# A change to a kernel

A Trainium2 kernel in Tile for eight cores. Each change is traced through the code before it is run; then its result is given, and at the end why.

## The inputs

From the reference program:

~~~python
D_MODEL = 2048
BATCH = 1
SEQ = 256
DEPTH = 2
PLE_DIM = 256
EPS = 1e-6
QBLK = 128
NEG_INF = -1e30
BIG = 1e6
NSA_HEADS = 8
NSA_KV = 2
NSA_GROUP = NSA_HEADS // NSA_KV
NSA_HD = 128
CMP_STRIDE = 16
CMP_LEN = 2 * CMP_STRIDE
SEL_LEN = 64
SEL_TOPK = 16
WIN = 512
N_BRANCH = 3
DIFF_HEADS = 8
DIFF_QK = 64
DIFF_V = 2 * DIFF_QK
A_Q = NSA_HEADS * NSA_HD
A_KV = NSA_KV * NSA_HD
A_GATE = NSA_HEADS * N_BRANCH
B_QK = DIFF_HEADS * 2 * DIFF_QK
B_V = DIFF_HEADS * DIFF_V
ATTN_IN = A_Q + 6 * A_KV + A_GATE + 2 * B_QK + B_V
MIX_OUT = A_Q + B_V
LRU_W = D_MODEL
LRU_BLOCKS = 8
LRU_BW = LRU_W // LRU_BLOCKS
CONV_W = 4
LRU_C = 8.0
D_FF = -(-8 * D_MODEL // (3 * 256)) * 256
N_ATTN = (DEPTH + 1) // 2
N_REC = DEPTH // 2
kernel_name = "hybrid_nsa_diff_rglru_trunk"
~~~

The reference program's inputs, by name, type and shape, before any split over the cores:

~~~text
x: bfloat16 [1, 256, 2048]
p: bfloat16 [2, 1, 256, 256]
g_mix: bfloat16 [2, 2048]
g_ffn: bfloat16 [2, 2048]
g_ple: bfloat16 [2, 2048]
g_final: bfloat16 [2048]
w_in_attn: bfloat16 [1, 2048, 5656]
cmp_pe_k: bfloat16 [1, 32, 128]
cmp_w1_k: bfloat16 [1, 32, 128, 128]
cmp_w2_k: bfloat16 [1, 128, 128]
cmp_pe_v: bfloat16 [1, 32, 128]
cmp_w1_v: bfloat16 [1, 32, 128, 128]
cmp_w2_v: bfloat16 [1, 128, 128]
diff_lq1: bfloat16 [1, 64]
diff_lk1: bfloat16 [1, 64]
diff_lq2: bfloat16 [1, 64]
diff_lk2: bfloat16 [1, 64]
diff_subln: bfloat16 [1, 8, 128]
w_out_attn: bfloat16 [1, 2048, 2048]
w_in_rec: bfloat16 [1, 2048, 4096]
conv_w: bfloat16 [1, 4, 2048]
conv_b: bfloat16 [1, 2048]
lru_wa: bfloat16 [1, 8, 256, 256]
lru_ba: bfloat16 [1, 2048]
lru_wx: bfloat16 [1, 8, 256, 256]
lru_bx: bfloat16 [1, 2048]
lru_lambda: bfloat16 [1, 2048]
w_out_rec: bfloat16 [1, 2048, 2048]
w_ffn_gate: bfloat16 [2, 2048, 5632]
w_ffn_up: bfloat16 [2, 2048, 5632]
w_ffn_down: bfloat16 [2, 5632, 2048]
w_ple_proj: bfloat16 [2, 256, 2048]
w_ple_gate: bfloat16 [2, 2048, 2048]
~~~

## The kernel

This version passes the check below. Parts that the changes do not touch are left out, as marked.

~~~python
import concourse.bass as bass
from concourse import mybir
A8 = ("core_a", "core_b", "hbm")
BF = mybir.dt.bfloat16
HF = mybir.dt.float16
F32 = mybir.dt.float32
I32 = mybir.dt.int32
ACT = mybir.ActivationFunctionType
ALU = mybir.AluOpType
AX = mybir.AxisListType
RG = [list(range(8))]
EPS = 1e-6
# ... lines 13 to 39 left out
def kernel(tc, ins, outs):
    nc = tc.nc
    V, S, PE, GP, SY = nc.vector, nc.scalar, nc.tensor, nc.gpsimd, nc.sync
    import contextlib
    es = contextlib.ExitStack()
    with es:
        cst = es.enter_context(tc.sbuf_pool(name="cst", bufs=1))
        wk = es.enter_context(tc.sbuf_pool(name="wk", bufs=2))
# ... lines 48 to 50 left out
        def acc():
            return pacc.tile([128, 4, 128], F32, name="acc")
        def small():
            return psm.tile([128, 128], F32, name="small")
        def trp(n, dt=BF):
            return ptr.tile([128, 8, 128], dt, name="trp" if dt == BF else "trh", tag="trp")
        pid_s = SY.partition_id()
        pid_v = V.partition_id()
        grp_v = V.snap(pid_v // 4)
        identf = cst.tile([128, 128], F32, name="identf")
        GP.memset(identf[:], 0.0)
        GP.affine_select(out=identf[:], in_=identf[:], compare_op=ALU.not_equal, fill=1.0, base=0,
                         pattern=[[-1, 128]], channel_multiplier=1)
        ident = cst.tile([128, 128], BF, name="ident")
        V.tensor_copy(ident[:], identf[:])
        identh = cst.tile([128, 128], HF, name="identh")
        V.tensor_copy(identh[:], identf[:])
        onesf = cst.tile([128, 128], F32, name="onesf")
        V.memset(onesf[:], 1.0)
        onec = cst.tile([128, 1], BF, name="onec")
        V.memset(onec[:], 1.0 / 2048.0)
        cmask = cst.tile([128, 128], BF, name="cmask")
        GP.memset(cmask[:], 0.0)
        GP.affine_select(out=cmask[:], in_=cmask[:], compare_op=ALU.is_ge, fill=NEG, base=0,
                         pattern=[[-1, 128]], channel_multiplier=1)
        kneg = cst.tile([128, 2, 15], BF, name="kneg")
        kval = cst.tile([128, 2, 15], F32, name="kval")
        GP.memset(kneg[:], 0.0)
        GP.memset(kval[:], 1.0)
# ... lines 80 to 177 stand in the diff
        for h in range(2):
# ... lines 179 to 199 stand in the diff
        SS = [[cst.tile([128, 8, 1], F32, name=f"SS{h}{i}") for i in range(6)] for h in range(2)]
        gi = [0, 0]
        def nextbuf(h):
# ... lines 203 to 209 stand in the diff
            sem_i[0] += 1
            inc = cc.remote_dma_broadcast_einops(dst, src, remote_sem=s, repeat="R p f -> S p R f")
            cc.wait_inc(s, inc, acquire=[dst])
        def alltoall(dst, src):
            s = cc.sems[sem_i[0]]
            sem_i[0] += 1
            inc = cc.remote_dma_broadcast_einops(dst, src, remote_sem=s, rearrange="R p S f -> S p R f")
            cc.wait_inc(s, inc, acquire=[dst])
        for h in range(2):
            ps = acc()
            pv = ps[:].rearrange("p a b -> p (a b)")
            for k in range(16):
                PE.matmul(pv[:, 0:195], X1[h][:, k, :], wkvg[:, k, :], start=(k == 0), stop=(k == 15))
            kvs = wk.tile([128, 195], HF, name="kvs")
            S.copy(kvs[:], pv[:, 0:195])
            gather(KV[h][:], kvs[:])
        dq = [cst.tile([128, 128], HF, name=f"dq{h}") for h in range(2)]
# ... lines 227 to 289 stand in the diff
        KT = cst.tile([128, 2, 2, 128], HF, name="KT")
        gg = [cst.tile([128, 3], F32, name=f"gg{h}") for h in range(2)]
        for h in range(2):
            kvf = KV[h][:].rearrange("p r c -> p (r c)")
            tp = trp(4, HF)
            for u in range(4):
                PE.transpose(tp[:, u, :], kvf[:, u * 128:(u + 1) * 128], identh[:])
            V.tensor_copy(rawT[:, :, h * 128:(h + 1) * 128], tp[:, 0:4, :])
            V.tensor_copy(sel[h][:], kvf[:, 512:1536].rearrange("p (u x) -> p u x", u=4)[:, :, bass.ds(grp_v * 128, 128)])
            gt = wk.tile([128, 3], F32, name="gt")
            V.tensor_copy(gt[:], kvf[:, bass.ds(pid_v * 3 + 1536, 3)])
            S.activation(gt[:], gt[:], ACT.Tanh, scale=0.5)
            V.tensor_scalar(out=gg[h][:], in0=gt[:], scalar1=0.5, scalar2=0.5, op0=ALU.mult, op1=ALU.add)
            tp = trp(2, HF)
            for u in range(2):
                PE.transpose(tp[:, u, :], sel[h][:, 2 * u, :], identh[:])
            V.tensor_copy(KT[:, :, h, :], tp[:, 0:2, :])
        xsel = cst.tile([128, 2, 2, 15, 4], HF, name="xsel")
        for kv in range(2):
            src = rawT[:, 2 * kv:2 * kv + 2, bass.ds(pid_v * 4, 240)].rearrange("p g (n s) -> p g n s", s=16)[:, :, :, 0:4]
            pe = col[:, 45 + 4 * kv:49 + 4 * kv].unsqueeze(1).broadcast_to([128, 15, 4])
            for g in range(2):
                V.tensor_tensor(out=xsel[:, kv, g], in0=src[:, g], in1=pe, op=ALU.add)
        ps = small()
# ... lines 314 to 325 left out
        V.tensor_tensor(out=zt[:], in0=z[:], in1=z[:], op=ALU.mult)
        V.tensor_scalar(out=zt[:], in0=zt[:], scalar1=0.044715, scalar2=1.0, op0=ALU.mult, op1=ALU.add)
        V.tensor_tensor(out=zt[:], in0=zt[:], in1=z[:], op=ALU.mult)
        S.activation(zt[:], zt[:], ACT.Tanh, scale=0.7978845608028654)
        gz = cst.tile([128, 2, 15], HF, name="gz")
        V.scalar_tensor_tensor(out=gz[:], in0=zt[:], scalar=1.0, in1=z[:], op0=ALU.add, op1=ALU.mult)
# ... lines 332 to 334 left out
        ps = small()
        PE.matmul(ps[:, 0:15], w2[:, 0, :], gz[:, 0, :], start=True, stop=True)
        V.tensor_scalar(out=kcT[:], in0=ps[:, 0:15], scalar1=0.5, scalar2=None, op0=ALU.mult)
        ps = small()
        PE.matmul(ps[0:15, :], gz[:, 1, :], w2[:, 1, :], start=True, stop=True)
        V.tensor_scalar(out=vc[0:15, :], in0=ps[0:15, :], scalar1=0.5, scalar2=None, op0=ALU.mult)
        Pc = cst.tile([128, 2, 128], HF, name="Pc")
        GP.memset(Pc[:], 0.0)
        for h in range(2):
            nk = 128 * (h + 1)
            mx = wk.tile([128, 3], F32, name="mx3")
            sm = wk.tile([128, 3], F32, name="sm3")
            P = wk.tile([128, 2, 256], HF, name="P")
            for c in range(2):
# ... lines 349 to 353 left out
                pf = ps[:, 0:h + 1, :].rearrange("p a b -> p (a b)")
# ... lines 355 to 359 left out
            V.reduce_max(mx[:, 2:3], ps[:, 0:15], axis=AX.X)
            sc = wk.tile([128, 15], F32, name="sc")
            V.tensor_scalar(out=sc[:], in0=ps[:, 0:15], scalar1=mx[:, 2:3], scalar2=None, op0=ALU.subtract)
            S.activation(sc[:], sc[:], ACT.Exp, accum_out=sm[:, 2:3])
            rc = wk.tile([128, 3], F32, name="rc3")
            V.reciprocal(rc[:], sm[:])
            V.tensor_tensor(out=rc[:, 0:2], in0=rc[:, 0:2], in1=gg[h][:, 1:3], op=ALU.mult)
            V.tensor_tensor(out=rc[:, 2:3], in0=rc[:, 2:3], in1=gg[h][:, 0:1], op=ALU.mult)
            for c in range(2):
                V.tensor_scalar(out=P[:, c, 0:nk], in0=P[:, c, 0:nk], scalar1=rc[:, c:c + 1], scalar2=None, op0=ALU.mult)
            V.scalar_tensor_tensor(out=Pc[:, h, 0:15], in0=sc[:], scalar=rc[:, 2:3], in1=kval[:, h, :], op0=ALU.mult, op1=ALU.mult)
            tp = trp(5, HF)
            n = 0
            for c in range(2):
                for kt in range(h + 1):
                    PE.transpose(tp[:, n, :], P[:, c, kt * 128:(kt + 1) * 128], identh[:])
                    n += 1
            PE.transpose(tp[:, n, :], Pc[:, h, :], identh[:])
            PT = wk.tile([128, 5, 128], HF, name="PT5")
            V.tensor_copy(PT[:, 0:n + 1, :], tp[:, 0:n + 1, :])
            ps = acc()
            n = 0
            for c in range(2):
                for kt in range(h + 1):
                    PE.matmul(ps[:, 0, :], sel[kt][:, 2 * c + 1, :], PT[:, n, :], start=(n == 0), stop=False)
# ... lines 385 to 391 stand in the diff
            hg = wk.tile([128, 2, 128], BF, name="hg")
            V.tensor_scalar(out=hg[:, 0, :], in0=H[h][:, 0, :], scalar1=col[:, gcol:gcol + 1], scalar2=None, op0=ALU.mult)
            S.activation(hg[:, 1, :], H[h][:, 1, :], ACT.Copy, scale=col[:, gcol + 1:gcol + 2])
            if final:
                tp = trp(2)
                for j in range(2):
                    PE.transpose(tp[:, j, :], hg[:, j, :], ident[:])
                hn = wk.tile([128, 2, 128], BF, name="hn", tag="us")
                V.tensor_copy(hn[:], tp[:, 0:2, :])
                hg = hn
            gather(buf[:], hg[:].rearrange("p a b -> p (a b)"))
            sq = wk.tile([128, 2, 128], BF, name="sq")
            S.activation(sq[:], H[h][:], ACT.Square)
            ps = small()
# ... lines 406 to 420 stand in the diff
            rb = wk.tile([128, 128], F32, name=f"rb{h}")
            bcast(y[:, 0:1], rb[:])
            return rb
        def out_proj(h, w, buf, attn):
# ... lines 425 to 431 stand in the diff
                                  start=(n == 0), stop=(n == 15))
                        n += 1
            V.tensor_tensor(out=H[h][:], in0=H[h][:], in1=ps[:, 0:2, :], op=ALU.add)
        HID = [cst.tile([128, 6, 128], BF, name=f"HID{h}") for h in range(2)]
        for h in range(2):
# ... lines 437 to 442 stand in the diff
                    for j in range(2):
# ... lines 444 to 450 stand in the diff
                ps = acc()
                if t0 < 4:
                    nt = 2
                    for t in range(2):
                        mm(ps[:, t, :], (t0 + t) * 128, (t0 + t + 1) * 128, 0)
                    for t in range(2):
                        mm(ps[:, 2 + t, :], (t0 + t) * 128, (t0 + t + 1) * 128, 1)
                    gsl, usl = ps[:, 0:2, :], ps[:, 2:4, :]
                else:
                    nt = 1
                    mm(ps[:, 0, :], 512, 640, 0)
                    mm(ps[:, 1, :], 512, 640, 1)
                    mm(ps[:, 2, :], 640, 704, None)
# ... lines 464 to 480 stand in the diff
            for b in range(4):
                ps = acc()
# ... lines 483 to 489 stand in the diff
                    V.tensor_copy(dst, src)
                else:
                    S.copy(dst, src)
            alltoall(nextbuf(h)[:], snd[:])
        def ffn_sum(h):
            ps = acc()
            pv = ps[:, 0:2, :].rearrange("p a b -> p (a b)")
            for r in range(8):
                PE.matmul(pv, ident[:], G[h][gi[h]][:, r, :], start=(r == 0), stop=(r == 7))
            V.tensor_tensor(out=H[h][:], in0=H[h][:], in1=ps[:, 0:2, :], op=ALU.add)
        PP = [[cst.tile([128, 2, 128], BF, name=f"PP{i}{h}") for h in range(2)] for i in range(2)]
        def ple_proj(i):
            for h in range(2):
                ps = acc()
                for j in range(2):
                    for d in range(2):
                        PE.matmul(ps[:, j, :], wpp[i][:, d, j * 128:(j + 1) * 128], pT[i][:, d, h, :], start=(d == 0), stop=(d == 1))
                S.activation(PP[i][h][:], ps[:, 0:2, :], ACT.Copy, scale=0.5)
        def ple(h, i, buf, rstd):
            ps = acc()
            for j in range(2):
                n = 0
                for r in range(8):
                    for jj in range(2):
                        PE.matmul(ps[:, j, :], wpg[i][:, 2 * r + jj, j * 128:(j + 1) * 128], buf[:, r, jj * 128:(jj + 1) * 128],
                                  start=(n == 0), stop=(n == 15))
                        n += 1
            rb = rbcast(h, rstd)
            zz = wk.tile([128, 2, 128], F32, name="gs")
            V.tensor_tensor(out=zz[:], in0=ps[:, 0:2, :], in1=rb[:].unsqueeze(1).broadcast_to([128, 2, 128]), op=ALU.mult)
            S.activation(zz[:], zz[:], ACT.Tanh, scale=0.5)
            V.scalar_tensor_tensor(out=zz[:], in0=zz[:], scalar=1.0, in1=PP[i][h][:], op0=ALU.add, op1=ALU.mult)
            V.tensor_tensor(out=H[h][:], in0=H[h][:], in1=zz[:], op=ALU.add)
# ... lines 523 to 525 left out
        V.tensor_scalar(out=lt[:, 2:4], in0=lt[:, 2:4], scalar1=1.0, scalar2=None, op0=ALU.add)
        S.activation(lt[:, 4:6], lt[:, 2:4], ACT.Ln)
        V.tensor_scalar(out=lt[:, 6:8], in0=col[:, 42:44], scalar1=-1.0, scalar2=0.0, op0=ALU.mult, op1=ALU.max)
        V.tensor_tensor(out=lt[:, 4:6], in0=lt[:, 4:6], in1=lt[:, 6:8], op=ALU.add)
        V.tensor_scalar(out=lt[:, 8:10], in0=lt[:, 4:6], scalar1=-4.0, scalar2=None, op0=ALU.mult)
        V.tensor_scalar(out=lt[:, 10:12], in0=lt[:, 4:6], scalar1=4.0, scalar2=None, op0=ALU.mult)
        hb = cst.tile([128, 4], F32, name="hb")
        V.tensor_scalar(out=hb[:], in0=col[:, 38:42], scalar1=0.5, scalar2=None, op0=ALU.mult)
        xb = cst.tile([128, 2, 259], F32, name="xb")
        GP.memset(xb[:, :, 0:3], 0.0)
        hs = cst.tile([128, 2, 256], F32, name="hs")
        def rec_in(h, buf, rstd):
            ps = acc()
            for g in range(2):
                for j in range(2):
                    n = 0
                    for r in range(8):
                        for jj in range(2):
                            PE.matmul(ps[:, 2 * g + j, :], wir[:, 2 * r + jj, g, j * 128:(j + 1) * 128],
                                      buf[:, r, jj * 128:(jj + 1) * 128], start=(n == 0), stop=(n == 15))
                            n += 1
            rb = rbcast(h, rstd)
            rbb = rb[:].unsqueeze(1).broadcast_to([128, 2, 128])
            t0 = 128 * h
            V.tensor_tensor(out=xb[:, :, 3 + t0:131 + t0], in0=ps[:, 0:2, :], in1=rbb, op=ALU.mult)
            tmp = cst.tile([128, 6, 2, 128], F32, name="tmp", tag="xN" if h == 0 else "wkvg")
            yb, xc, aa, a2 = (tmp[:, i] for i in range(4))
            th = tmp[:, 4:6].rearrange("p a b c -> p (a b) c")
            V.tensor_tensor(out=yb, in0=ps[:, 2:4, :], in1=rbb, op=ALU.mult)
            xcb = wk.tile([128, 2, 128], BF, name="xcb", tag="us")
            for j in range(2):
                V.tensor_scalar(out=xc[:, j, :], in0=xb[:, j, t0:t0 + 128], scalar1=col[:, 28 + j:29 + j],
                                scalar2=col[:, 36 + j:37 + j], op0=ALU.mult, op1=ALU.add)
                for w in range(1, 4):
                    V.scalar_tensor_tensor(out=xc[:, j, :], in0=xb[:, j, t0 + w:t0 + w + 128],
                                           scalar=col[:, 28 + 2 * w + j:29 + 2 * w + j], in1=xc[:, j, :],
                                           op0=ALU.mult, op1=ALU.add)
            S.copy(xcb[:], xc)
            gp = acc()
            for w in range(2):
                for j in range(2):
                    for d in range(2):
# ... lines 568 to 574 stand in the diff
            V.tensor_tensor(out=a2, in0=aa, in1=aa, op=ALU.mult)
            V.scalar_tensor_tensor(out=a2, in0=a2, scalar=1.0, in1=th[:, 0:2, :], op0=ALU.add, op1=ALU.mult)
            S.activation(a2, a2, ACT.Sqrt, scale=0.25)
            V.scalar_tensor_tensor(out=xc, in0=th[:, 2:4, :], scalar=1.0, in1=xc, op0=ALU.add, op1=ALU.mult)
            V.tensor_tensor(out=xc, in0=xc, in1=a2, op=ALU.mult)
            ro = wk.tile([128, 2, 128], BF, name="ro", tag="sl")
# ... lines 581 to 631 stand in the diff
~~~

## The check

Each version is built for the chip and then run in the instruction-level simulator with its race detector on. The run must end, and the outputs must be finite and agree with the reference within bounds. A version can fail by a data race, a semaphore race, a deadlock, NaN or inf, wrong values, a read of memory that it has not written, or a refusal by the build. The simulator fills memory that was never written with NaN and refuses most reads of bytes that still belong to an earlier tile. Tile gives a tile its slot at its first write; tiles of one tag take their slots in the order in which the code first writes them, while other ready work may be reordered; a deadlock over slots is found when the kernel is built.

## Change 1, to the kernel above

~~~diff
--- before.py
+++ after.py
@@ -80,98 +80,105 @@
         for t, fill in ((kneg, NEG), (kval, 0.0)):
             GP.affine_select(out=t[:], in_=t[:], compare_op=ALU.is_ge, fill=fill, base=-31,
                              pattern=[[128, 2], [-16, 15]], channel_multiplier=1)
+        issued = []
+        SYNC = mybir.DependencyInfo(mybir.DependencyClass.Sync, mybir.DependencyReason.DATA)
+        def ld(out, in_, ahead=2):
+            d = SY.dma_start(out=out, in_=in_)
+            if len(issued) >= ahead:
+                tc.add_manual_dep(d.ins, issued[-ahead], SYNC, reason="pace")
+            issued.append(d.ins.name)
+        def kview(ap):
+            return ap.rearrange("(k p) f -> p k f", p=128)
         xN = cst.tile([128, 2, 2048], BF, name="xN", tag="xN")
         xv = ins["x"][0].rearrange("(h p) d -> p h d", p=128)
-        for h in range(2):
-            SY.dma_start(out=xN[:, h, :], in_=xv[:, h, :])
+        win = kview(ins["w_in_attn"][0])
+        wkvg = cst.tile([128, 16, 195], BF, name="wkvg", tag="wkvg")
+        for h in range(2):
+            ld(xN[:, h, :], xv[:, h, :], 9)
+        gm = cst.tile([16, 128], BF, name="gm")
+        S.dma_start(out=gm[:], in_=ins["g_mix"][0].rearrange("(j p) -> j p", p=128))
+        for b in range(2):
+            ld(wkvg[:, 8 * b:8 * b + 8, :], win[:, 8 * b:8 * b + 8, bass.ds(pid_s * 195 + 1024, 195)], 9)
         st = cst.tile([64, 128], BF, name="st")
         GP.memset(st[:], 0.0)
-        def stage_rows(r0, n, src, eng=S):
+        def stage_rows(r0, n, src, eng):
             eng.dma_start(out=st[r0:r0 + n, :], in_=src)
-        stage_rows(0, 16, ins["g_mix"][0].rearrange("(j p) -> j p", p=128))
-        stage_rows(18, 4, ins["g_ffn"].rearrange("i (j p) -> (i j) p", p=128))
-        stage_rows(22, 4, ins["g_ple"].rearrange("i (j p) -> (i j) p", p=128))
-        stage_rows(26, 2, ins["g_final"].rearrange("(j p) -> j p", p=128))
-        stage_rows(28, 8, ins["conv_w"][0].rearrange("w (j p) -> (w j) p", p=128))
+        stage_rows(45, 4, ins["cmp_pe_k"][0], S)
+        stage_rows(49, 4, ins["cmp_pe_v"][0], S)
+        stage_rows(44, 1, ins["diff_subln"][0], S)
+        stage_rows(18, 4, ins["g_ffn"].rearrange("i (j p) -> (i j) p", p=128), S)
+        stage_rows(22, 4, ins["g_ple"].rearrange("i (j p) -> (i j) p", p=128), GP)
+        stage_rows(26, 2, ins["g_final"].rearrange("(j p) -> j p", p=128), GP)
+        stage_rows(28, 8, ins["conv_w"][0].rearrange("w (j p) -> (w j) p", p=128), GP)
         for r0, nm in ((36, "conv_b"), (38, "lru_ba"), (40, "lru_bx"), (42, "lru_lambda")):
-            stage_rows(r0, 2, ins[nm][0].rearrange("(j p) -> j p", p=128))
-        stage_rows(44, 1, ins["diff_subln"][0])
-        stage_rows(45, 4, ins["cmp_pe_k"][0])
-        stage_rows(49, 4, ins["cmp_pe_v"][0])
+            stage_rows(r0, 2, ins[nm][0].rearrange("(j p) -> j p", p=128), GP)
         lq = cst.tile([128, 4, 64], BF, name="lq")
         for i, nm in enumerate(("diff_lq1", "diff_lk1", "diff_lq2", "diff_lk2")):
             S.dma_start(out=lq[:, i, :], in_=ins[nm][0].partition_broadcast(128))
-        win = ins["w_in_attn"][0].rearrange("(k p) f -> p k f", p=128)
-        wkvg = cst.tile([128, 16, 195], BF, name="wkvg", tag="wkvg")
-        SY.dma_start(out=wkvg[:], in_=win[:, :, bass.ds(pid_s * 195 + 1024, 195)])
         xs = cst.tile([128, 2, 256], BF, name="xs")
         wqq = cst.tile([128, 4, 16, 128], BF, name="wqq", tag="wqq")
         for i, off in enumerate((2584, 3608, 4632, 0)):
-            SY.dma_start(out=wqq[:, i], in_=win[:, :, bass.ds(pid_s * 128 + off, 128)])
-        SY.dma_start(out=xs[:], in_=xv[:, :, bass.ds(pid_s * 256, 256)])
-        SY.dma_start(out=st[16:18, :], in_=ins["g_mix"][1, bass.ds(pid_s * 256, 256)].rearrange("(j p) -> j p", p=128))
+            for b in range(2):
+                ld(wqq[:, i, 8 * b:8 * b + 8], win[:, 8 * b:8 * b + 8, bass.ds(pid_s * 128 + off, 128)])
         w1 = cst.tile([128, 2, 4, 128], BF, name="w1")
         w2 = cst.tile([128, 2, 128], BF, name="w2")
         for i, s_ in enumerate(("k", "v")):
-            SY.dma_start(out=w1[:, i], in_=ins["cmp_w1_" + s_][0].rearrange("l d e -> d l e"))
-            SY.dma_start(out=w2[:, i], in_=ins["cmp_w2_" + s_][0])
-        pN = cst.tile([128, 2, 2, 256], BF, name="pN")
-        SY.dma_start(out=pN[:], in_=ins["p"][:, 0].rearrange("i (h p) d -> p i h d", p=128))
+            ld(w1[:, i], ins["cmp_w1_" + s_][0].rearrange("l d e -> d l e"), 3)
+            ld(w2[:, i], ins["cmp_w2_" + s_][0], 3)
+        ld(st[16:18, :], ins["g_mix"][1, bass.ds(pid_s * 256, 256)].rearrange("(j p) -> j p", p=128), 3)
+        ld(xs[:], xv[:, :, bass.ds(pid_s * 256, 256)], 3)
         wo = [cst.tile([128, 16, 256], BF, name="wo0", tag="wo"), None]
-        wgu = cst.tile([128, 16, 2, 704], BF, name="wgu")
+        for b in (1, 0):
+            ld(wo[0][:, 8 * b:8 * b + 8], kview(ins["w_out_attn"][0])[:, 8 * b:8 * b + 8])
+        CW = (256, 256, 192)
+        wgu = [None, None, None]
+        wd = [None] * 4
         wgt = cst.tile([128, 16, 2, 64], BF, name="wgt")
-        wd = cst.tile([128, 6, 2048], BF, name="wd")
-        GP.memset(wd[0:64, 5, :], 0.0)
+        def load_gu(i):
+            for c in range(3):
+                wgu[c] = cst.tile([128, 16, 2, CW[c]], BF, name=f"wgu{c}_{i}", tag=f"wgu{c}")
+                for gu, nm in enumerate(("w_ffn_gate", "w_ffn_up")):
+                    src = kview(ins[nm][i])
+                    for b in range(2):
+                        ld(wgu[c][:, 8 * b:8 * b + 8, gu, :], src[:, 8 * b:8 * b + 8, 256 * c:256 * c + CW[c]])
+        def load_dn(i):
+            dn = ins["w_ffn_down"][i]
+            for b in range(4):
+                if i == 0:
+                    wd[b] = cst.tile([128, 6, 512], BF, name=f"wd{b}")
+                    GP.memset(wd[b][0:64, 5, :], 0.0)
+                ld(wd[b][:, 0:5, :], dn[0:640, 512 * b:512 * b + 512].rearrange("(k p) f -> p k f", p=128))
+                ld(wd[b][64:128, 5, :], dn[640:704, 512 * b:512 * b + 512], 3)
         wpg = [None, None]
         wpp = [cst.tile([128, 2, 256], BF, name=f"wpp{i}") for i in range(2)]
         wax = cst.tile([128, 2, 2, 256], BF, name="wax")
-        def kview(ap):
-            return ap.rearrange("(k p) f -> p k f", p=128)
-        def load_ffn(i):
-            for k in range(0, 16, 4):
-                for gu, nm in enumerate(("w_ffn_gate", "w_ffn_up")):
-                    SY.dma_start(out=wgu[:, k:k + 4, gu, :], in_=kview(ins[nm][i])[:, k:k + 4, :])
-                GP.tensor_copy(wgt[:, k:k + 4], wgu[:, k:k + 4, :, 640:704])
-            dn = ins["w_ffn_down"][i]
-            for k in range(5):
-                SY.dma_start(out=wd[:, k, :], in_=dn[k * 128:(k + 1) * 128, :])
-            SY.dma_start(out=wd[64:128, 5, :], in_=dn[640:704, :])
+        pN = cst.tile([128, 2, 2, 256], BF, name="pN")
         def load_ple(i):
-            SY.dma_start(out=wpp[i][:], in_=kview(ins["w_ple_proj"][i]))
-            SY.dma_start(out=wpg[i][:], in_=kview(ins["w_ple_gate"][i]))
-        SY.dma_start(out=wo[0][:], in_=kview(ins["w_out_attn"][0]))
-        load_ffn(0)
-        def newton(x, n, np_=128):
-            t = wk.tile([128, n], I32, name=f"nw_t{n}")
-            y = wk.tile([128, n], F32, name=f"nw_y{n}")
-            q = wk.tile([128, n], F32, name=f"nw_q{n}")
-            V.tensor_scalar(out=t[:], in0=x.bitcast(I32), scalar1=1, scalar2=None, op0=ALU.logical_shift_right)
-            V.tensor_scalar(out=y[:].bitcast(I32), in0=t[:], scalar1=-1.0, scalar2=1597463007.0, op0=ALU.mult, op1=ALU.add)
-            for _ in range(3):
-                V.tensor_tensor(out=q[:], in0=y[:], in1=y[:], op=ALU.mult)
-                V.scalar_tensor_tensor(out=q[:], in0=q[:], scalar=-0.5, in1=x, op0=ALU.mult, op1=ALU.mult)
-                V.scalar_tensor_tensor(out=y[:], in0=q[:], scalar=1.5, in1=y[:], op0=ALU.add, op1=ALU.mult)
+            wpg[i] = cst.tile([128, 16, 256], BF, name=f"wpg{i}", tag="wpg")
+            ld(wpp[i][:], kview(ins["w_ple_proj"][i]))
+            for b in range(2):
+                ld(wpg[i][:, 8 * b:8 * b + 8], kview(ins["w_ple_gate"][i])[:, 8 * b:8 * b + 8])
+        load_gu(0)
+        load_dn(0)
+        ld(pN[:], ins["p"][:, 0].rearrange("i (h p) d -> p i h d", p=128))
+        def newton(x):
+            y = wk.tile([128, 1], F32, name="nw_y")
+            q = wk.tile([128, 1], F32, name="nw_q")
+            V.tensor_scalar(out=y[:].bitcast(I32), in0=x.bitcast(I32), scalar1=-0.5, scalar2=1597463007.0, op0=ALU.mult, op1=ALU.add)
+            for c in (-3.0, -12.0):
+                V.scalar_tensor_tensor(out=q[:], in0=y[:], scalar=y[:, 0:1], in1=x, op0=ALU.mult, op1=ALU.mult)
+                V.scalar_tensor_tensor(out=y[:], in0=q[:], scalar=c, in1=y[:], op0=ALU.add, op1=ALU.mult)
             return y
         def bcast(col, out):
             dg = wk.tile([128, 128], F32, name="dg")
-            V.tensor_scalar(out=dg[:], in0=identf[:], scalar1=col, scalar2=None, op0=ALU.mult)
+            V.tensor_scalar(out=dg[:], in0=identf[:], scalar1=col, scalar2=0.0625, op0=ALU.mult, op1=ALU.mult)
             ps = small()
             PE.matmul(ps[:], onesf[:], dg[:], start=True, stop=True)
             V.tensor_copy(out, ps[:])
-        stp = trp(1)
-        PE.transpose(stp[:, 0, 0:64], st[:], ident[0:64, 0:64])
-        col = cst.tile([128, 64], F32, name="col")
-        V.tensor_copy(col[:], stp[:, 0, 0:64])
-        subl = cst.tile([128, 1], F32, name="subl")
-        V.tensor_scalar(out=subl[:], in0=col[:, 44:45], scalar1=0.8, scalar2=None, op0=ALU.mult)
-        lm = cst.tile([128, 8], F32, name="lm")
-        for i in range(2):
-            lj = wk.tile([128, 64], F32, name="lj")
-            V.tensor_tensor(out=lj[:], in0=lq[:, 2 * i, :], in1=lq[:, 2 * i + 1, :], op=ALU.mult)
-            V.reduce_sum(lm[:, i:i + 1], lj[:], axis=AX.X)
-        S.activation(lm[:, 2:4], lm[:, 0:2], ACT.Exp)
-        V.tensor_tensor(out=lm[:, 4:5], in0=lm[:, 3:4], in1=lm[:, 2:3], op=ALU.subtract)
-        V.tensor_scalar(out=lm[:, 5:6], in0=lm[:, 4:5], scalar1=-0.2, scalar2=None, op0=ALU.add)
+        gmp = trp(1)
+        PE.transpose(gmp[:, 0, 0:16], gm[:], ident[0:16, 0:16])
+        gmc = cst.tile([128, 16], F32, name="gmc")
+        V.tensor_copy(gmc[:], gmp[:, 0, 0:16])
         jk = cst.tile([128, 2, 2048], HF, name="jk", tag="wpg")
         ssx = cst.tile([128, 2], F32, name="ssx")
         X1 = [cst.tile([128, 16, 128], HF, name=f"X1{h}", tag=f"X1{h}") for h in range(2)]
@@ -179,21 +186,18 @@
             S.activation(jk[:, h, :], xN[:, h, :], ACT.Square, accum_out=ssx[:, h:h + 1])
             vx = wk.tile([128, 1], F32, name="vx")
             V.tensor_scalar(out=vx[:], in0=ssx[:, h:h + 1], scalar1=1.0 / 2048, scalar2=EPS, op0=ALU.mult, op1=ALU.add)
-            y = newton(vx[:], 1)
-            V.tensor_scalar(out=jk[:, h, :], in0=xN[:, h, :], scalar1=y[:, 0:1], scalar2=None, op0=ALU.mult)
+            y = newton(vx[:])
+            ys = wk.tile([128, 1], F32, name="ys")
+            V.tensor_scalar(out=ys[:], in0=y[:], scalar1=0.0625, scalar2=None, op0=ALU.mult)
+            V.tensor_scalar(out=jk[:, h, 0:1024], in0=xN[:, h, 0:1024], scalar1=ys[:, 0:1], scalar2=None, op0=ALU.mult)
+            S.activation(jk[:, h, 1024:2048], xN[:, h, 1024:2048], ACT.Copy, scale=ys[:, 0:1])
             for b in range(2):
                 tp = trp(8, HF)
                 for k in range(8):
                     kk = b * 8 + k
                     PE.transpose(tp[:, k, :], jk[:, h, kk * 128:(kk + 1) * 128], identh[:])
                 V.tensor_tensor(out=X1[h][:, b * 8:b * 8 + 8, :], in0=tp[:],
-                                in1=col[:, b * 8:b * 8 + 8].unsqueeze(2).broadcast_to([128, 8, 128]), op=ALU.mult)
-        H = [cst.tile([128, 2, 128], F32, name=f"H{h}") for h in range(2)]
-        for h in range(2):
-            tp = trp(2)
-            for j in range(2):
-                PE.transpose(tp[:, j, :], xs[:, h, j * 128:(j + 1) * 128], ident[:])
-            V.tensor_copy(H[h][:], tp[:, 0:2, :])
+                                in1=gmc[:, b * 8:b * 8 + 8].unsqueeze(2).broadcast_to([128, 8, 128]), op=ALU.mult)
         G = [[cst.tile([128, 8, 256], BF, name=f"G{h}{i}") for i in range(2)] for h in range(2)]
         KV = [cst.tile([128, 8, 195], HF, name=f"KV{h}") for h in range(2)]
         ZR = cst.tile([128, 8, 60], F32, name="ZR")
@@ -203,7 +207,7 @@
             gi[h] ^= 1
             return G[h][gi[h]]
         allb = [KV[0], KV[1], ZR] + G[0] + G[1] + SS[0] + SS[1]
-        cc = es.enter_context(tc.collective(replica_groups=RG, shared_outs=[t[:] for t in allb], sems=40))
+        cc = es.enter_context(tc.collective(replica_groups=RG, shared_outs=[t[:] for t in allb], sems=44))
         sem_i = [0]
         def gather(dst, src):
             s = cc.sems[sem_i[0]]
@@ -227,63 +231,36 @@
         qa = [cst.tile([128, 128], HF, name=f"qa{h}") for h in range(2)]
         dk = cst.tile([128, 2, 128], HF, name="dk")
         dv = cst.tile([128, 2, 128], HF, name="dv")
-        for h in range(2):
-            ps = acc()
-            for i in range(4):
+        pq = [acc() for h in range(2)]
+        for i in range(4):
+            for h in range(2):
+                ps = pq[h]
                 for k in range(16):
                     a, b = (X1[h][:, k, :], wqq[:, i, k, :]) if i == 2 else (wqq[:, i, k, :], X1[h][:, k, :])
                     PE.matmul(ps[:, i, :], a, b, start=(k == 0), stop=(k == 15))
-            V.tensor_scalar(out=dq[h][:], in0=ps[:, 0, :], scalar1=0.125, scalar2=None, op0=ALU.mult)
-            V.tensor_copy(dk[:, h, :], ps[:, 1, :])
-            S.copy(dv[:, h, :], ps[:, 2, :])
-            S.activation(qa[h][:], ps[:, 3, :], ACT.Copy, scale=128.0 ** -0.5)
-        pT = [cst.tile([128, 2, 2, 128], BF, name=f"pT{i}") for i in range(2)]
+                if i == 0:
+                    V.tensor_scalar(out=dq[h][:], in0=ps[:, 0, :], scalar1=0.125, scalar2=None, op0=ALU.mult)
+                elif i == 1:
+                    V.tensor_copy(dk[:, h, :], ps[:, 1, :])
+                elif i == 2:
+                    S.copy(dv[:, h, :], ps[:, 2, :])
+                else:
+                    S.activation(qa[h][:], ps[:, 3, :], ACT.Copy, scale=128.0 ** -0.5)
+        OS = [cst.tile([128, 2, 128], BF, name=f"OS{h}") for h in range(2)]
+        stp = trp(1)
+        PE.transpose(stp[:, 0, 0:64], st[:], ident[0:64, 0:64])
+        col = cst.tile([128, 64], F32, name="col")
+        V.tensor_copy(col[:], stp[:, 0, 0:64])
+        subl = cst.tile([128, 1], F32, name="subl")
+        V.tensor_scalar(out=subl[:], in0=col[:, 44:45], scalar1=0.8 / 16, scalar2=None, op0=ALU.mult)
+        lm = cst.tile([128, 8], F32, name="lm")
         for i in range(2):
-            tp = trp(4)
-            for h in range(2):
-                for d in range(2):
-                    PE.transpose(tp[:, d * 2 + h, :], pN[:, i, h, d * 128:(d + 1) * 128], ident[:])
-            V.tensor_copy(pT[i][:].rearrange("p d h t -> p (d h) t"), tp[:, 0:4, :])
-        OS = [cst.tile([128, 2, 128], BF, name=f"OS{h}") for h in range(2)]
-        for h in range(2):
-            nk = 128 * (h + 1)
-            mx = wk.tile([128, 2], F32, name="mx")
-            sm = wk.tile([128, 2], F32, name="sm")
-            P = wk.tile([128, 2, 256], HF, name="P")
-            for c in range(2):
-                ps = acc()
-                r = slice(64 * c, 64 * c + 64)
-                for kt in range(h + 1):
-                    PE.matmul(ps[:, kt, :], dq[h][r, :], dk[r, kt, :], start=True, stop=(kt < h))
-                    if kt == h:
-                        PE.matmul(ps[:, kt, :], ident[:], cmask[:], start=False, stop=True)
-                pf = ps[:, 0:h + 1, :].rearrange("p a b -> p (a b)")
-                V.reduce_max(mx[:, c:c + 1], pf, axis=AX.X, negate=True)
-                S.activation(P[:, c, 0:nk], pf, ACT.Exp, bias=mx[:, c:c + 1], accum_out=sm[:, c:c + 1])
-            rc = wk.tile([128, 2], F32, name="rc")
-            V.reciprocal(rc[:], sm[:])
-            V.tensor_tensor(out=rc[:, 1:2], in0=rc[:, 1:2], in1=lm[:, 5:6], op=ALU.mult)
-            V.tensor_scalar(out=P[:, 1, 0:nk], in0=P[:, 1, 0:nk], scalar1=rc[:, 1:2], scalar2=None, op0=ALU.mult)
-            V.scalar_tensor_tensor(out=P[:, 0, 0:nk], in0=P[:, 0, 0:nk], scalar=rc[:, 0:1], in1=P[:, 1, 0:nk],
-                                   op0=ALU.mult, op1=ALU.add)
-            tp = trp(2, HF)
-            for kt in range(h + 1):
-                PE.transpose(tp[:, kt, :], P[:, 0, kt * 128:(kt + 1) * 128], identh[:])
-            PT = wk.tile([128, 5, 128], HF, name="PT5")
-            V.tensor_copy(PT[:, 0:h + 1, :], tp[:, 0:h + 1, :])
-            ps = acc()
-            for kt in range(h + 1):
-                PE.matmul(ps[:, 0, :], PT[:, kt, :], dv[:, kt, :], start=(kt == 0), stop=(kt == h))
-            oj = wk.tile([128, 128], F32, name="oj", tag="ts")
-            so = wk.tile([128, 1], F32, name="so")
-            S.activation(oj[:], ps[:, 0, :], ACT.Square, accum_out=so[:])
-            V.tensor_scalar(out=so[:], in0=so[:], scalar1=1.0 / 128, scalar2=EPS, op0=ALU.mult, op1=ALU.add)
-            y = newton(so[:], 1)
-            ob = wk.tile([128, 128], BF, name="ob")
-            V.tensor_scalar(out=ob[:], in0=ps[:, 0, :], scalar1=y[:, 0:1], scalar2=None, op0=ALU.mult)
-            tp = trp(1)
-            PE.transpose(tp[:, 0, :], ob[:], ident[:])
-            V.tensor_scalar(out=OS[h][:, 1, :], in0=tp[:, 0, :], scalar1=subl[:, 0:1], scalar2=None, op0=ALU.mult)
+            lj = wk.tile([128, 64], F32, name="lj")
+            V.tensor_tensor(out=lj[:], in0=lq[:, 2 * i, :], in1=lq[:, 2 * i + 1, :], op=ALU.mult)
+            V.reduce_sum(lm[:, i:i + 1], lj[:], axis=AX.X)
+        S.activation(lm[:, 2:4], lm[:, 0:2], ACT.Exp)
+        V.tensor_tensor(out=lm[:, 4:5], in0=lm[:, 3:4], in1=lm[:, 2:3], op=ALU.subtract)
+        V.tensor_scalar(out=lm[:, 5:6], in0=lm[:, 4:5], scalar1=-0.2, scalar2=None, op0=ALU.add)
         rawT = cst.tile([128, 4, 272], HF, name="rawT")
         GP.memset(rawT[:, :, 256:272], 0.0)
         sel = [cst.tile([128, 4, 128], HF, name=f"sel{h}") for h in range(2)]
@@ -385,7 +362,60 @@
                     n += 1
             PE.matmul(ps[:, 0, :], vc[:], PT[:, n, :], start=False, stop=True)
             S.copy(OS[h][:, 0, :], ps[:, 0, :])
-            gather(nextbuf(h)[:], OS[h][:].rearrange("p a b -> p (a b)"))
+            gather(nextbuf(h)[:, :, 0:128], OS[h][:, 0, :])
+        for h in range(2):
+            nk = 128 * (h + 1)
+            mx = wk.tile([128, 2], F32, name="mx")
+            sm = wk.tile([128, 2], F32, name="sm")
+            P = wk.tile([128, 2, 256], HF, name="P")
+            for c in range(2):
+                ps = acc()
+                r = slice(64 * c, 64 * c + 64)
+                for kt in range(h + 1):
+                    PE.matmul(ps[:, kt, :], dq[h][r, :], dk[r, kt, :], start=True, stop=(kt < h))
+                    if kt == h:
+                        PE.matmul(ps[:, kt, :], ident[:], cmask[:], start=False, stop=True)
+                pf = ps[:, 0:h + 1, :].rearrange("p a b -> p (a b)")
+                V.reduce_max(mx[:, c:c + 1], pf, axis=AX.X, negate=True)
+                S.activation(P[:, c, 0:nk], pf, ACT.Exp, bias=mx[:, c:c + 1], accum_out=sm[:, c:c + 1])
+            rc = wk.tile([128, 2], F32, name="rc")
+            V.reciprocal(rc[:], sm[:])
+            V.tensor_tensor(out=rc[:, 1:2], in0=rc[:, 1:2], in1=lm[:, 5:6], op=ALU.mult)
+            V.tensor_scalar(out=P[:, 1, 0:nk], in0=P[:, 1, 0:nk], scalar1=rc[:, 1:2], scalar2=None, op0=ALU.mult)
+            V.scalar_tensor_tensor(out=P[:, 0, 0:nk], in0=P[:, 0, 0:nk], scalar=rc[:, 0:1], in1=P[:, 1, 0:nk],
+                                   op0=ALU.mult, op1=ALU.add)
+            tp = trp(2, HF)
+            for kt in range(h + 1):
+                PE.transpose(tp[:, kt, :], P[:, 0, kt * 128:(kt + 1) * 128], identh[:])
+            PT = wk.tile([128, 5, 128], HF, name="PT5")
+            V.tensor_copy(PT[:, 0:h + 1, :], tp[:, 0:h + 1, :])
+            ps = acc()
+            for kt in range(h + 1):
+                PE.matmul(ps[:, 0, :], PT[:, kt, :], dv[:, kt, :], start=(kt == 0), stop=(kt == h))
+            oj = wk.tile([128, 128], F32, name="oj", tag="ts")
+            so = wk.tile([128, 1], F32, name="so")
+            S.activation(oj[:], ps[:, 0, :], ACT.Square, accum_out=so[:])
+            V.tensor_scalar(out=so[:], in0=so[:], scalar1=1.0 / 128, scalar2=EPS, op0=ALU.mult, op1=ALU.add)
+            y = newton(so[:])
+            ob = wk.tile([128, 128], BF, name="ob")
+            V.tensor_scalar(out=ob[:], in0=ps[:, 0, :], scalar1=y[:, 0:1], scalar2=None, op0=ALU.mult)
+            tp = trp(1)
+            PE.transpose(tp[:, 0, :], ob[:], ident[:])
+            V.tensor_scalar(out=OS[h][:, 1, :], in0=tp[:, 0, :], scalar1=subl[:, 0:1], scalar2=None, op0=ALU.mult)
+            gather(G[h][1][:, :, 128:256], OS[h][:, 1, :])
+        H = [cst.tile([128, 2, 128], F32, name=f"H{h}") for h in range(2)]
+        for h in range(2):
+            tp = trp(2)
+            for j in range(2):
+                PE.transpose(tp[:, j, :], xs[:, h, j * 128:(j + 1) * 128], ident[:])
+            V.tensor_copy(H[h][:], tp[:, 0:2, :])
+        pT = [cst.tile([128, 2, 2, 128], BF, name=f"pT{i}") for i in range(2)]
+        for i in range(2):
+            tp = trp(4)
+            for h in range(2):
+                for d in range(2):
+                    PE.transpose(tp[:, d * 2 + h, :], pN[:, i, h, d * 128:(d + 1) * 128], ident[:])
+            V.tensor_copy(pT[i][:].rearrange("p d h t -> p (d h) t"), tp[:, 0:4, :])
         ssi = [0, 0]
         def publish(h, gcol, final=False):
             buf = nextbuf(h)
@@ -406,15 +436,14 @@
             for j in range(2):
                 PE.matmul(ps[:, 0:1], sq[:, j, :], onec[:], start=(j == 0), stop=(j == 1))
             ssend = wk.tile([128, 1], F32, name="ssend")
-            V.tensor_copy(ssend[:], ps[:, 0:1])
+            V.tensor_scalar(out=ssend[:], in0=ps[:, 0:1], scalar1=EPS / 8, scalar2=None, op0=ALU.add)
             sb = SS[h][ssi[h]]
             ssi[h] += 1
             gather(sb[:], ssend[:])
             def rstd():
                 vx = wk.tile([128, 1], F32, name="vx")
                 V.reduce_sum(vx[:], sb[:].rearrange("p r o -> p (r o)"), axis=AX.X)
-                V.tensor_scalar(out=vx[:], in0=vx[:], scalar1=EPS, scalar2=None, op0=ALU.add)
-                return newton(vx[:], 1)
+                return newton(vx[:])
             return rstd
         def rbcast(h, rstd):
             y = rstd()
@@ -425,7 +454,7 @@
             ps = acc()
             for j in range(2):
                 n = 0
-                for jj in range(2):
+                for jj in (1, 0) if attn else (0, 1):
                     for r in range(8):
                         kt = (jj * 8 + r) if attn else (2 * r + jj)
                         PE.matmul(ps[:, j, :], w[:, kt, j * 128:(j + 1) * 128], buf[:, r, jj * 128:(jj + 1) * 128],
@@ -437,6 +466,9 @@
             GP.memset(HID[h][0:64, 5, :], 0.0)
         def ffn_in(h, buf, rstd):
             rb = rbcast(h, rstd)
+            if h == 0:
+                for k in range(0, 16, 4):
+                    V.tensor_copy(wgt[:, k:k + 4], wgu[2][:, k:k + 4, :, 128:192])
             def mm(out, lo, hi, gu):
                 n = 0
                 for r in range(8):
@@ -444,7 +476,7 @@
                         if gu is None:
                             w = wgt[:, 2 * r + j].rearrange("p g f -> p (g f)")
                         else:
-                            w = wgu[:, 2 * r + j, gu, lo:hi]
+                            w = wgu[lo // 256][:, 2 * r + j, gu, lo % 256:lo % 256 + 128]
                         PE.matmul(out, w, buf[:, r, j * 128:(j + 1) * 128], start=(n == 0), stop=(n == 15))
                         n += 1
             for t0 in (0, 2, 4):
@@ -464,17 +496,21 @@
                     gsl, usl = ps[:, 0:1, :], ps[:, 1:2, :]
                 rbb = rb[:].unsqueeze(1).broadcast_to([128, nt, 128])
                 gs = wk.tile([128, 2, 128], F32, name="gs")
+                th = wk.tile([128, 2, 128], F32, name="th")
                 us = wk.tile([128, 2, 128], BF, name="us")
                 sl = wk.tile([128, 2, 128], BF, name="sl")
                 V.tensor_tensor(out=gs[:, 0:nt], in0=gsl, in1=rbb, op=ALU.mult)
-                S.activation(sl[:, 0:nt], gs[:, 0:nt], ACT.Silu)
-                V.tensor_tensor(out=us[:, 0:nt], in0=usl, in1=rbb, op=ALU.mult)
+                S.activation(th[:, 0:nt], gs[:, 0:nt], ACT.Tanh, scale=0.5)
+                V.scalar_tensor_tensor(out=us[:, 0:nt], in0=usl, scalar=0.5, in1=rbb, op0=ALU.mult, op1=ALU.mult)
+                V.scalar_tensor_tensor(out=sl[:, 0:nt], in0=th[:, 0:nt], scalar=1.0, in1=gs[:, 0:nt], op0=ALU.add, op1=ALU.mult)
                 V.tensor_tensor(out=HID[h][:, t0:t0 + nt, :], in0=us[:, 0:nt], in1=sl[:, 0:nt], op=ALU.mult)
                 if t0 == 4:
                     ts = wk.tile([128, 128], F32, name="ts")
-                    tl = wk.tile([128, 128], BF, name="tl")
+                    tl = wk.tile([128, 128], F32, name="tl")
                     V.tensor_tensor(out=ts[:], in0=ps[:, 2, :], in1=rb[:], op=ALU.mult)
-                    S.activation(tl[64:128, :], ts[0:64, :], ACT.Silu)
+                    S.activation(tl[0:64, :], ts[0:64, :], ACT.Tanh, scale=0.5)
+                    V.scalar_tensor_tensor(out=ts[0:64, :], in0=tl[0:64, :], scalar=1.0, in1=ts[0:64, :], op0=ALU.add, op1=ALU.mult)
+                    S.activation(tl[64:128, :], ts[0:64, :], ACT.Copy, scale=0.5)
                     V.tensor_tensor(out=HID[h][64:128, 5, :], in0=ts[64:128, :], in1=tl[64:128, :], op=ALU.mult)
         def ffn_down(h):
             snd = cst.tile([128, 8, 256], BF, name="snd", tag=f"X1{h}")
@@ -483,7 +519,7 @@
                 for m in range(4):
                     mt = 4 * b + m
                     for k in range(6):
-                        PE.matmul(ps[:, m, :], wd[:, k, mt * 128:(mt + 1) * 128], HID[h][:, k, :], start=(k == 0), stop=(k == 5))
+                        PE.matmul(ps[:, m, :], wd[b][:, k, m * 128:(m + 1) * 128], HID[h][:, k, :], start=(k == 0), stop=(k == 5))
                 dst = snd[:, 2 * b:2 * b + 2, :].rearrange("p s f -> p (s f)")
                 src = ps[:].rearrange("p a b -> p (a b)")
                 if b % 2 == 0:
@@ -568,7 +604,12 @@
                         PE.matmul(gp[:, 2 * w + j, :], wax[:, w, d, j * 128:(j + 1) * 128], xcb[:, d, :], start=(d == 0), stop=(d == 1))
             for q in range(4):
                 S.activation(th[:, q, :], gp[:, q, :], ACT.Tanh, scale=0.5, bias=hb[:, q:q + 1])
-            S.activation(yb, yb, ACT.Gelu_apprx_tanh)
+            gl = wk.tile([128, 2, 128], F32, name="gs")
+            V.tensor_tensor(out=gl[:], in0=yb, in1=yb, op=ALU.mult)
+            V.tensor_scalar(out=gl[:], in0=gl[:], scalar1=0.044715, scalar2=1.0, op0=ALU.mult, op1=ALU.add)
+            V.tensor_tensor(out=gl[:], in0=gl[:], in1=yb, op=ALU.mult)
+            S.activation(gl[:], gl[:], ACT.Tanh, scale=0.7978845608028654)
+            V.scalar_tensor_tensor(out=yb, in0=gl[:], scalar=1.0, in1=yb, op0=ALU.add, op1=ALU.mult)
             for j in range(2):
                 S.activation(aa[:, j, :], th[:, j, :], ACT.Exp, scale=lt[:, 8 + j:9 + j], bias=lt[:, 8 + j:9 + j])
                 S.activation(th[:, j, :], th[:, j, :], ACT.Tanh, scale=lt[:, 10 + j:11 + j], bias=lt[:, 10 + j:11 + j])
@@ -581,51 +622,59 @@
             for j in range(2):
                 init = 0.0 if h == 0 else hs[:, j, t0 - 1:t0]
                 V.tensor_tensor_scan(hs[:, j, t0:t0 + 128], aa[:, j, :], xc[:, j, :], init, ALU.mult, ALU.add)
-            V.tensor_tensor(out=ro[:], in0=hs[:, :, t0:t0 + 128], in1=yb, op=ALU.mult)
+            V.scalar_tensor_tensor(out=ro[:], in0=hs[:, :, t0:t0 + 128], scalar=0.5, in1=yb, op0=ALU.mult, op1=ALU.mult)
             gather(nextbuf(h)[:], ro[:].rearrange("p a b -> p (a b)"))
+        load_ple(0)
         wir = cst.tile([128, 16, 2, 256], BF, name="wir", tag="wqq")
         wrv = kview(ins["w_in_rec"][0])
         for g in range(2):
-            SY.dma_start(out=wir[:, :, g, :], in_=wrv[:, :, bass.ds(pid_s * 256 + 2048 * g, 256)])
-        SY.dma_start(out=wax[:, 0], in_=kview(ins["lru_wa"][0, 0]))
-        SY.dma_start(out=wax[:, 1], in_=kview(ins["lru_wx"][0, 0]))
+            for b in range(2):
+                ld(wir[:, 8 * b:8 * b + 8, g, :], wrv[:, 8 * b:8 * b + 8, bass.ds(pid_s * 256 + 2048 * g, 256)])
+        ld(wax[:, 0], kview(ins["lru_wa"][0, 0]))
+        ld(wax[:, 1], kview(ins["lru_wx"][0, 0]))
         HH = (0, 1)
+        rs_ = [None, None]
+        with tc.high_priority():
+            for h in HH:
+                out_proj(h, wo[0], G[h][1], True)
+                rs_[h] = publish(h, 18)
         for i in range(2):
             for h in HH:
-                out_proj(h, wo[i], G[h][gi[h]], i == 0)
+                ffn_in(h, G[h][gi[h]], rs_[h])
+                ffn_down(h)
+                if i == 0 and h == 0:
+                    ple_proj(0)
             if i == 0:
                 wo[1] = cst.tile([128, 16, 256], BF, name="wo1", tag="wo")
-                SY.dma_start(out=wo[1][:], in_=kview(ins["w_out_rec"][0]))
-            rs_ = [publish(h, 18 + 2 * i) for h in HH]
+                for b in range(2):
+                    ld(wo[1][:, 8 * b:8 * b + 8], kview(ins["w_out_rec"][0])[:, 8 * b:8 * b + 8])
+                load_gu(1)
+                load_dn(1)
+            with tc.high_priority():
+                for h in HH:
+                    ffn_sum(h)
+                    y = publish(h, 22 + 2 * i)
+                    ple(h, i, G[h][gi[h]], y)
+                    if i == 0:
+                        y = publish(h, 16)
+                        rec_in(h, G[h][gi[h]], y)
+                        out_proj(h, wo[1], G[h][gi[h]], False)
+                        rs_[h] = publish(h, 20)
+                    else:
+                        y = publish(h, 26, final=True)()
+                        fo = cst.tile([128, 2048], BF, name="fo", tag=f"X1{h}")
+                        src = G[h][gi[h]][:].rearrange("p r f -> p (r f)")
+                        ov = outs[0][0].rearrange("(h p) d -> p h d", p=128)
+                        for q in range(2):
+                            c = slice(1024 * q, 1024 * q + 1024)
+                            if q == 0:
+                                V.tensor_scalar(out=fo[:, c], in0=src[:, c], scalar1=y[:, 0:1], scalar2=0.0625, op0=ALU.mult, op1=ALU.mult)
+                                SY.dma_start(out=ov[:, h, c], in_=fo[:, c])
+                            else:
+                                ys = wk.tile([128, 1], F32, name="ys")
+                                V.tensor_scalar(out=ys[:], in0=y[:], scalar1=0.0625, scalar2=None, op0=ALU.mult)
+                                S.activation(fo[:, c], src[:, c], ACT.Copy, scale=ys[:, 0:1])
+                                S.dma_start(out=ov[:, h, c], in_=fo[:, c])
             if i == 0:
-                wpg[0] = cst.tile([128, 16, 256], BF, name="wpg0", tag="wpg")
-                load_ple(0)
-                ple_proj(0)
-            for h in HH:
-                ffn_in(h, G[h][gi[h]], rs_[h])
-            for h in HH:
-                ffn_down(h)
-            if i == 0:
-                load_ffn(1)
-            rs_ = []
-            for h in HH:
-                ffn_sum(h)
-                rs_.append(publish(h, 22 + 2 * i))
-            for h in HH:
-                ple(h, i, G[h][gi[h]], rs_[h])
-            if i == 0:
-                wpg[1] = cst.tile([128, 16, 256], BF, name="wpg1", tag="wpg")
                 load_ple(1)
                 ple_proj(1)
-                rs_ = [publish(h, 16) for h in HH]
-                for h in HH:
-                    rec_in(h, G[h][gi[h]], rs_[h])
-            else:
-                rs_ = [publish(h, 26, final=True) for h in HH]
-                ov = outs[0][0].rearrange("(h p) d -> p h d", p=128)
-                for h in HH:
-                    y = rs_[h]()
-                    fo = cst.tile([128, 2048], BF, name="fo", tag=f"X1{h}")
-                    src = G[h][gi[h]][:].rearrange("p r f -> p (r f)")
-                    V.tensor_scalar(out=fo[:], in0=src, scalar1=y[:, 0:1], scalar2=None, op0=ALU.mult)
-                    SY.dma_start(out=ov[:, h, :], in_=fo[:])
~~~

### Trace

1. Hunks in order.
 - Loads go through `ld`, a paced `SY.dma_start`. `gm` is new. `wgu` becomes three tags and `wd` four tiles. `newton` is rewritten, `bcast` scales by 0.0625, and `gmc` replaces columns 0:16 of `col`.
 - The x norm adds `ys`, and `H` moves down. `sems=40` becomes 44.
 - The projections hold two `acc` tiles in `pq`. `col`, `subl` and `lm` move down, and differential attention moves behind NSA with a separate gather into half of G.
 - `ssend` carries EPS/8. `out_proj` takes `jj` as (1, 0) for attention. `wgt` is filled inside `ffn_in`. Silu and Gelu become Tanh forms.
 - The main loop is reordered per h under `tc.high_priority()`.

2. Does the new Newton still give rsqrt? The seed is y0, and q = x·y0². `c=-3.0` gives y0(q−3), which is −2·y1 with y1 = y0(1.5−0.5q). Second trip: q = 4x·y1², so (q−12)(−2y1) = 8y1(3−x·y1²) = 16·y2. The result is positive and 16 times rsqrt. Consumers: `ys` multiplies by 0.0625, `bcast` by 0.0625, `subl` holds `0.8 / 16`, and both output halves take 0.0625. None is missed in print. Two trips from a 3.5% seed leave roughly 5e-6. The integer seed −0.5·i + magic replaces the shift, a change of at most half a unit. The values hold.

3. EPS: eight cores each add EPS/8, and `rstd` sums the eight, so EPS is added once.

4. Activations. FFN: `sl` = (1+tanh(g/2))·g = 2·silu(g), and `us` = 0.5·u. Tail: `ts[0:64]` becomes 2·silu, then `tl[64:128]` = 0.5 of it, times `ts[64:128]`. `tl` is read only after both writes. Rec: `yb` becomes 2·gelu, and `ro` takes 0.5. `usl` is the only PSUM input of its instruction, since `rbb` is SBUF, so the Trainium skill's PSUM rule of one PSUM tensor input for VectorE is kept.

5. Weight indexing. lo = 0, 128 select `wgu[0]` at 0, 128; lo = 256, 384 select `wgu[1]`; lo = 512 selects `wgu[2]` 0:128. `wgt` copies 128:192, which is columns 640:704. For `wd`, mt = 4b+m becomes tile b, columns m·128. Rows 0:64 of k=5 are zeroed by GP for i = 0 and stay zero for i = 1. For `attn`, kt = 8+r with `jj=1` pairs with G columns 128:256, the differential half. These agree.

6. Does any read precede its writer? `gm` is loaded before its transpose. `st` rows 0:16 stay zero from the memset, and `col[:, 0:16]` has no printed reader now. `col`, `lm` and `subl` are written before the `xsel` stage and the attention that read them. `pT` and `H` come before `ple_proj` and `out_proj`. `wgt` is copied in the h = 0 call, and h = 1 reuses it. `wpg[0]` is filled by `load_ple(0)` before the loop; `wpg[1]` at the end of i = 0, after both `ple(h, 0)`.

7. Could slots or pacing deadlock? `jk` writes tag `wpg` first, then `wpg0`, then `wpg1`, each after the earlier tile's last traced reader. `wgu{c}_1` is traced after both `ffn_in` at i = 0. `wir` follows all `wqq` reads. `wo1` follows both attention projections. X1 tags go X1, snd, snd, fo. The pacing edge makes each `ld` depend on an earlier one: with ahead=2 on the one two back, with 9 on nine back, guarded by `len(issued) >= ahead`. Every edge points backward in trace order, so no cycle appears. `pq` needs two live `acc` slots; the pool sizes are in lines 48-50, left out. The first writes are h = 0 then h = 1, which suits two or more.

8. PSUM in `pq`: slice i+1 starts in the bank from which slice i is being read. `start` clears bits, not data, and slice i is already complete. Tile serializes two engines in one bank, so no collision follows.

9. Semaphores: KV 2, ZR presumably 1 (in the omitted part), attention 4, publishes 12 × 2 = 24, rec 2, alltoall 4: 37, under 44. `SS` per h: 18, 22, 16, 20, 24, 26 are six, equal to the allocation. Each transfer owns its semaphore.

10. Can a peer overwrite a G buffer still in use? Sequence per h: attention G1, publish18 G0, alltoall G1, publish22 G0, publish16 G1, rec G0, publish20 G1, alltoall G0, publish24 G1, publish26 G0.
 - The first alltoall into G1 needs `HID`, which needs every peer's publish18 data, and each peer sent that after its own G1 reads in `out_proj`.
 - publish22 into G0 follows `ffn_sum`, which needs every peer's alltoall, sent after that peer's `ffn_in` reads of G0.
 - publish16 into G1 follows `ple`, which needs all publish22 data, sent after `ffn_sum` read G1. rec into G0 follows all publish16, sent after `ple` read G0.
 - The same argument runs to publish26, which follows `ple`, hence all publish24, sent after `ffn_sum` read G0.
 The two attention gathers write disjoint halves of G1, from disjoint halves of `OS`. The priority change cannot break these data edges.

11. Space, since it looks close. Printed `cst`: constants 2016; loads and weights through `pN` 123488; `gmc`, `jk`, `ssx`, X1 16480; G, KV, ZR, SS 24960; dq to dv 2048; OS, col, subl, lm 1344; rawT to xsel 5792; gz, Pc and small ones about 864; H and pT 4096; HID 3072; PP 2048; lt, hb, xb, hs 4224. Sum 190432. `wk` is about 10368 × 2 = 20736. Total about 211168 against about 208 KiB. Growth is about 2.8 KiB, mostly `th`, `tl` and `gm`. Tiles in the left-out lines may take several hundred bytes more, so the margin is thin and cannot be closed exactly; the printed sum fits.

12. Builder names: `tc.high_priority()` and the partial `dst` `G[h][1][:, :, 128:256]` are uses that the printed kernel did not have. The slice is [128, 8, 128], matching source [128, 128] under "S p R f". The Trainium skill does not say whether a slice is refused.

13. Weighing: no race, wrong value or cycle was found. The residual risks are SBUF space first, then `pacc` depth. The riskiest new access is the half-buffer gather into `G[h][1]`, closed by its own semaphore with `acquire=[dst]` and by the send chain of step 10. The forecast is a pass, with a build refusal as the main alternative.

Verdict before the run: it passes the check (chance of passing: 76 in 100).

### Result

The version passed the check.

## Why change 1 passed

A near version read memory that it had not written, or went out of bounds:

~~~text
concourse.bass_interp.WorkerFailure: Worker process crashed during simulation: 2 (exit code 1), 6 (exit code 1), 7 (exit code 1)
Worker 2 raised RuntimeError: Attempt to read data for sbuf tensor wd0_1_1632 (id: 197) accessed memory that's potentially conflicting with
- wd0_0_206 (line 147, id: 32)
(The other workers' errors are in this exception's `raised`, and on stderr.)
~~~

From that version to this one:

~~~diff
--- before.py
+++ after.py
@@ -145,6 +145,6 @@
             dn = ins["w_ffn_down"][i]
             for b in range(4):
-                wd[b] = cst.tile([128, 6, 512], BF, name=f"wd{b}_{i}", tag=f"wd{b}")
                 if i == 0:
+                    wd[b] = cst.tile([128, 6, 512], BF, name=f"wd{b}")
                     GP.memset(wd[b][0:64, 5, :], 0.0)
                 ld(wd[b][:, 0:5, :], dn[0:640, 512 * b:512 * b + 512].rearrange("(k p) f -> p k f", p=128))
~~~

The easiest place to break is the padding of the down-projection weights. A core's down-projection rows end at 704 (`dn[640:704, ...]`), so `ld(wd[b][64:128, 5, :], ...)` fills only partitions 64:128 of k = 5. `PE.matmul(ps[:, m, :], wd[b][:, k, m * 128:(m + 1) * 128], ...)` reads all 128. Partitions 0:64 come solely from `GP.memset(wd[b][0:64, 5, :], 0.0)`, which runs under `if i == 0`.

The line that keeps this right is `wd[b] = cst.tile([128, 6, 512], BF, name=f"wd{b}")`, inside the same `if`. Each block is one tile for both layers, so `load_dn(1)` rewrites the other bytes and the zeros still belong to the tile that is read.

The near version made a tile per layer, `name=f"wd{b}_{i}", tag=f"wd{b}"`, outside the `if`. Layer 1's tile took layer 0's slot, but no instruction wrote its partitions 0:64 at k = 5. The message names that pair: a read of `wd0_1_1632` met bytes of `wd0_0_206`. That the read is the k = 5 matmul is likely; the message does not name the instruction.

The rule is the check's: most reads of bytes that still belong to an earlier tile are refused, this one among them. The change itself splits `wd` into four tiles, so the near fault lies in lines it touches.

On a chip. No chip run of this version is shown, and a pass in the simulator leaves that open.

The trace in hindsight. The forecast was right. Step 5 decided it: "zeroed by GP for i = 0 and stay zero for i = 1". It did not quote the single allocation that makes this true, and step 13 ranked another access as riskiest.

Step 2 is false in "a change of at most half a unit": VectorE converts integers to fp32, exact only below 2^24, and x near 1 has bits near 1065353216, where fp32 spacing is 64, so the seeds can differ by more.

Step 4 is false in "`tl` is read only after both writes": `tl[0:64]` is read before `tl[64:128]` is written; each half follows its own write.

Step 9's ZR count, step 7's `pacc` depth and step 11's total rested on left-out lines. The pass settles build space, slots and the half-buffer gather in the simulator.

To carry over. When a weight tile is split or reloaded per layer and its padding is zeroed only for the first layer, check that later layers write into that same tile and do not allocate a new one of the same tag.
